# A change to a kernel

A Trainium2 kernel in raw Bass. Each change is traced through the code before it is run; then its result is given, and at the end why.

## The inputs

From the reference program:

~~~python
D_MODEL = 1024
BATCH = 1
SEQ = 512
DEPTH = 1
CHUNK = 64
Q_BLOCK = 128
NORM_EPS = 1e-5
POOL_WIDTH = D_MODEL // 2
POOL_WINDOWS = (2, 4, 8, 16)
POOL_GROUPS = len(POOL_WINDOWS)
POOL_GROUP_DIM = POOL_WIDTH // POOL_GROUPS
DIFF_HEADS = 4
DIFF_HEAD_DIM = 64
DIFF_V_DIM = 2 * DIFF_HEAD_DIM
DIFF_WIDTH = DIFF_HEADS * DIFF_V_DIM
QK_WIDTH = DIFF_HEADS * 2 * DIFF_HEAD_DIM
MIX_WIDTH = POOL_WIDTH + DIFF_WIDTH
IN_WIDTH = POOL_WIDTH + 2 * QK_WIDTH + DIFF_WIDTH
ROT_DIM = DIFF_HEAD_DIM // 4
ROPE_THETA = 500000.0
MEM_LEN = 256
X_HEADS = 4
X_HEAD_DIM = D_MODEL // X_HEADS
N_EXPERTS = 32
TOP_K = 4
D_EXPERT = D_MODEL
SWIGLU_ALPHA = 1.702
SWIGLU_LIMIT = 7.0
EXPERT_BLOCK = 128
HEAD_DIM = 64
RWKV_HEADS = 12
RWKV_WIDTH = RWKV_HEADS * HEAD_DIM
DECAY_LORA = 64
ICLR_LORA = 64
GATE_LORA = 128
ATTN_GROUPS = ((128, 1), (512, 4), (2048, 16))
HEADS_PER_GROUP = 4
ATTN_HEADS = HEADS_PER_GROUP * len(ATTN_GROUPS)
ATTN_WIDTH = ATTN_HEADS * HEAD_DIM
ATTN_BLOCK = 128
def setup_inputs(seed=0):
    out = dict(first_inputs(seed))
    for name, value in second_inputs(seed + 1).items():
        if name != "x":
            out[name + "_2"] = value
    return out
def setup_inputs(seed=0):
    import zlib
    import numpy as np
    out = dict(_drawn_inputs(seed))
    spreads = {}
    factors = {'lambda_k2': 5.774,
     'xattn_norm_g': 8.0,
     'mem_norm_g': 6.171,
     'b_gu': 32.221,
     'b_down': 35.615,
     'g_post_mix_2': 3.784,
     'w2_2': 8.0,
     'lnx_w_2': 4.282,
     'lnx_b_2': 8.0,
     'g_pre_ffn_2': 2.891,
     'g_post_ffn_2': 3.934,
     'ffn_norm_g': 4.378,
     'b_router': 6.622}
    for name, (base, spread) in spreads.items():
        noise = np.random.default_rng([zlib.crc32(name.encode()), seed]).standard_normal(out[name].shape)
        drawn = base * np.exp(spread * noise) if base else spread * noise
        out[name] = __import__('jax').numpy.asarray(drawn.astype(out[name].dtype))
    for name, factor in factors.items():
        out[name] = (out[name] * factor).astype(out[name].dtype)
    return out
~~~

## The kernel

This version passes the check below. Parts that the changes do not touch are left out, as marked.

~~~python
import math
from contextlib import ExitStack, nullcontext
import concourse.bass as bass
from concourse import mybir
from concourse.alu_op_type import AluOpType as ALU
F32 = mybir.dt.float32
F32R = mybir.dt.float32r
BF16 = mybir.dt.bfloat16
I32 = mybir.dt.int32
U32 = mybir.dt.uint32
ACT = mybir.ActivationFunctionType
AX = mybir.AxisListType
P = 128
D = 1024
KD = D // P
S = 512
NT = S // P
# ... lines 18 to 23 left out
HD = 64
# ... lines 25 to 28 left out
TOPK = 4
CAP = 128
RW = 768
RT = RW // P
# ... lines 33 to 94 left out
class Machine:
    def __init__(self, nc, ctx, dram, units):
        self.nc, self.dram, self.ctx = nc, dram, ctx
        self.ring = Ring(nc, ctx, units)
        self.psum = ctx.enter_context(nc.psum_tensor("psum", [P, 8, 512], F32))
        self.ps = [self.psum[:, i, :] for i in range(8)]
        self.X = ctx.enter_context(nc.sbuf_tensor("X", [P, NT, D], F32))
        self.cols = ctx.enter_context(nc.sbuf_tensor("cols", [P, NCOLS], F32))
        self.ident = ctx.enter_context(nc.sbuf_tensor("ident", [P, P], F32))
# ... lines 104 to 111 left out
    def sem(self, name):
        return self.ctx.enter_context(self.nc.semaphore(name))
# ... lines 114 to 119 left out
        o, _ = COLS[name]
        return self.cols[:, o + i:o + i + n]
    def const(self, name, more=0):
        o, n = CONST[name]
        return self.dram["consts"][:, o:o + n + more]
    def row(self, name, part=P):
# ... lines 126 to 129 left out
        self.sem, self.base = m.named(name)
        self.m, self.name = m, name
    def at(self, n):
        return self.base + n
    def end(self, n):
        self.m.counts[self.name] = self.base + n
def stage_signals(m, *names):
    return [Signal(m, n) for n in names]
def norm(m, st, src, nt, eps, xn, width=D, row=None, gate=None, dst=None, parts=None, scale=None, shift=None,
         spill=None, out=None, split=None):
    nc, ps = m.nc, m.ps
    tmp = st.enter_context(nc.sbuf_tensor(m.name("norm_stats"), [P, 4, nt], F32))
    squares, mean, root, scaled, turned, loaded, rowed, stored, whole, rounded = stage_signals(
        m, "norm_squares", "norm_mean", "norm_root", "norm_scaled", "norm_turned", "row_loaded",
        "norm_rowed", "norm_stored", "norm_whole", "norm_rounded")
# ... lines 145 to 251 left out
        self.m, self.first, self.widths = m, m.ring.next_use + ahead, widths
# ... lines 253 to 255 left out
        self.rounded, self.ready = stage_signals(m, "weights_rounded", "weights_split")
# ... lines 257 to 261 left out
        ring, (u, w, high, low) = self.m.ring, self.parts_of(i)
        act.wait_ge(ring.landed[u % NSLOT], 16 * (u // NSLOT + 1))
        before = self.places[i][1] if i in self.places else i - 2
# ... lines 265 to 277 left out
        ring = self.m.ring
# ... lines 279 to 288 left out
    def end(self, n):
        self.rounded.end(n), self.ready.end(n)
def split_tile(m, w, x, ktiles, j, bank, n=S, column=None):
# ... lines 292 to 300 left out
def split_tiles(m, pe, w, x, ktiles, tiles, i, done, n=S, banks=8):
# ... lines 302 to 305 left out
    done, freed, loaded, angle, sines, roped, pooled, partner, pool_out, y_rounded = stage_signals(
        m, "tile_done", "tile_freed", "tables_loaded", "angle_step", "sines", "rot_done", "pooled", "partner_used", "pool_done",
        "y_rounded")
# ... lines 309 to 434 left out
def diff_attention(m, st, qk, v, neglam, y, mod, split):
    nc, ps = m.nc, m.ps
    N = DH * NT
    sb = lambda name, shape: st.enter_context(nc.sbuf_tensor(name, shape, F32))
# ... lines 439 to 441 left out
    loaded, scored, maxed, expd, combined, turned, turned_out, made, out_copied, vs, os_, oturn, y_rounded, squared = stage_signals(
# ... lines 443 to 573 left out
    done, freed, fetched, squares, mean, root, scaled, turned, rounded = stage_signals(
        m, "tile_done", "tile_freed", "tokens_loaded", "norm_squares", "norm_mean", "norm_root", "norm_scaled", "norm_turned",
        "norm_rounded")
# ... lines 577 to 652 left out
    done, freed, squares, mean, root, scaled, turned, rounded, parted = stage_signals(
        m, "tile_done", "tile_freed", "norm_squares", "norm_mean", "norm_root", "norm_scaled", "norm_turned", "norm_rounded", "x_parted")
# ... lines 655 to 776 left out
def cross_attention(m, st, q, kT, vm, o, split):
# ... lines 778 to 780 left out
    sb = lambda name, shape: st.enter_context(nc.sbuf_tensor(name, shape, F32))
    p, pT, stat = sb("x_probs", [P, 4, MEM]), sb("x_probs_T", [P, 2, MT, S]), sb("x_stats", [P, N, 4])
    o_high, o_low = o
    scored, maxed, expd, combined, turned, turned_out, made, out_copied, vs, biased, o_rounded = stage_signals(
# ... lines 785 to 872 left out
class SplitBiases:
# ... lines 874 to 876 left out
        self.loaded, self.step = stage_signals(m, "biases_loaded", "small_step")
    def load(self, act):
        m, full, loaded = self.m, self.full, self.loaded
        for i in range(3):
            act.dma_start(full[E * i:E * i + E, :], m.dram["b_gu"]).then_inc(loaded.sem, 16)
    def split(self, pool):
        Q, full, bias, loaded, step = self.m.nc.gpsimd, self.full, self.bias, self.loaded, self.step
# ... lines 884 to 897 left out
def experts(m, st, lists, members, late, bias, eye, table, hidden):
    nc, ps, ring = m.nc, m.ps, m.ring
    sb = lambda name, shape, dt=F32: st.enter_context(nc.sbuf_tensor(name, shape, dt))
# ... lines 901 to 909 left out
        h_rounded, h_split, down_done, y_copied, y_stored, sel_g_ready, rounded, ready, onehot, listed = stage_signals(
            m, "index_ready", "x_gathered", "x_turned", "x_rounded", "x_ready", "gu_done", "gate_ready", "gu_freed", "sigmoid_done",
            "h_step", "h_ready", "h_turned", "h_rounded", "h_split", "down_done", "y_copied", "y_stored", "sel_gu_ready",
            "weights_rounded", "weights_split", "rank_onehot", "listed")
# ... lines 914 to 1161 left out
def moe_exit(m, members, bias, eye, flag, dense, gates, slots, table, table_over, hidden, place, x, scale, shift, rr, Z, split):
# ... lines 1163 to 1165 left out
    at = lambda kb, name, shape, dt=F32: place.at(kb, f"exit_{name}", shape, dt)
# ... lines 1167 to 1187 left out
    added, weighed, squares, mean, root, scaled, turned, whole_made, rounded, over_added, diagonal, summed, cleared, dense_turned, dense_copied, shifted, over_tables = stage_signals(
        m, "experts_added", "row_weighed", "norm_squares", "norm_mean", "norm_root", "norm_scaled", "norm_turned",
        "norm_whole", "norm_rounded", "over_added", "gate_diagonal", "rows_summed", "over_cleared", "turned",
        "turned_copied", "shifted", "over_tables")
    landed = [Signal(m, f"fetched{i}") for i in range(N)]
    over_landed = [Signal(m, f"fetched_over{i}") for i in range(4)]
    rows, rows_over = (z.rearrange("e s d -> (e s) d") for z in (table, table_over))
# ... lines 1195 to 1200 left out
    with nc.Block() as block:
# ... lines 1202 to 1319 left out
        def _(act):
# ... lines 1321 to 1349 left out
            def high_parts(t):
                for h in range(2):
                    made = (whole_made, shifted)[h]
# ... lines 1353 to 1373 left out
        def _(dve):
# ... lines 1375 to 1438 left out
            def low_parts(t):
                for h in range(2):
                    dve.wait_ge(rounded.sem, rounded.at(2 * t + h + 1))
                    made = (whole_made, shifted)[h]
# ... lines 1443 to 1463 left out
class Modulation:
    def __init__(self, m, st, out, half):
        self.m, self.out, self.half = m, out, half
        sb = lambda name, shape: st.enter_context(m.nc.sbuf_tensor(m.name(name), shape, F32))
        self.silu_c, self.row, self.ones = sb("silu_c", [P, KD, 32]), sb("mod_row", [P, 2, UC]), sb("mod_ones", [P, 1])
        self.silu, self.made, self.copied, self.turned, self.step, self.cleared = stage_signals(
            m, "silu_done", "mod_made", "mod_copied", "mod_turned", "mod_step", "mod_cleared")
# ... lines 1471 to 1478 left out
        m, T = self.m, self.m.nc.tensor
# ... lines 1480 to 1497 left out
    def copy(self, act, i):
        if i < self.UNITS:
            act.wait_ge(self.made.sem, self.made.at(i + 1))
            self.m.nc.scalar.copy(self.row[:, i % 2, :], self.m.ps[7][:, 0:UC]).then_inc(self.copied.sem, 1)
# ... lines 1502 to 1512 left out
def project_attention(m, st, x, split, qk, v, Z, rr, masks, kept_X):
    nc, ps = m.nc, m.ps
    sb = lambda name, shape, dt=F32: st.enter_context(nc.sbuf_tensor(name, shape, dt))
    rot, cs, sn, t1, t2 = sb("rot2", [P, P]), sb("cos2", [P, S]), sb("sin2", [P, S]), sb("rot2_a", [P, S]), sb("rot2_b", [P, S])
    done, freed, loaded, step, partner, roped = stage_signals(
        m, "tile_done", "tile_freed", "tables_loaded", "rope_step", "partner_used", "rot_done")
    X_stored, masks_loaded, scaled = stage_signals(m, "X_stored", "row_loaded", "norm_scaled")
# ... lines 1520 to 1598 left out
def dilated_attention(m, st, qk, v, oT, kept, masks, mod, split, room):
    nc, ps = m.nc, m.ps
    N = 2 * NT
    sb = lambda name, shape, dt=F32: st.enter_context(nc.sbuf_tensor(name, shape, dt))
# ... lines 1603 to 1606 left out
    scored, masked, maxed, expd, combined, turned, turned_out, made, out_copied, vs, stored = stage_signals(
# ... lines 1608 to 1618 left out
    before = [sum(parts[:i]) for i in range(N + 1)]
# ... lines 1620 to 1736 left out
def rwkv_inputs(m, st, x, split, R, K, V, KA, B, wend, pg, bonus):
    nc, ps = m.nc, m.ps
    sb = lambda name, shape, dt=F32: st.enter_context(nc.sbuf_tensor(name, shape, dt))
    wa, sq, sums = sb("low_rank_in", [P, S]), sb("kk_squares", [P, S]), sb("bonus_sums", [P, 2, S])
    factor, keep_mu, keep_k = sb("key_factor", [P, S]), sb("keep_mu", [P, 20]), sb("keep_k", [P, RT])
    w2a2, heads, reset = sb("w2a2", [P, RW]), sb("heads", [P, P]), sb("reset", [P, S])
    sw, cs, before, a, W, Winv, Wprev, t1 = [m.X[:, i // 2, i % 2 * S:(i % 2 + 1) * S] for i in range(8)]
    loaded, done, scaled, low_rank, shifted, tanhed, rated, factored, scanned, parted, squared, rooted, raised, product, \
        summed, totalled, kept, weighed, step, pair_done, even_stored, odd_stored = stage_signals(
            m, "tables_loaded", "tile_done", "tile_freed", "low_rank_done", "shifted", "tanh_done", "rates_done", "rates_scaled",
            "scanned", "x_parted", "kk_squared", "kk_rooted", "decay_raised", "bonus_product", "kk_summed", "bonus_summed",
            "rows_summed", "row_weighed", "rwkv_step", "pair_done", "norm_stored", "rows_stored")
# ... lines 1749 to 1755 left out
    with nc.Block() as block:
# ... lines 1757 to 1760 left out
        def _(pe):
# ... lines 1762 to 1765 left out
            def bonus_sums(j):
# ... lines 1767 to 1769 left out
                T.matmul(ps[7][:, :], heads[:, :], t1, start=True, stop=True).then_inc(totalled.sem, 1)
# ... lines 1771 to 1798 left out
        def _(pool):
            Q = nc.gpsimd
            for j in range(RT):
                pool.wait_ge(scanned.sem, scanned.at(j + 1))
                Q.tensor_tensor(before, cs, sw, ALU.subtract).then_inc(parted.sem, 1)
                pool.wait_ge(factored.sem, factored.at(j + 1))
                pool.wait_ge(raised.sem, raised.at(3 * j + 2))
                Q.tensor_tensor(a, a, Winv, ALU.mult).then_inc(weighed.sem, 1)
        @block.scalar
        def _(act):
            act.dma_start(w2a2[:, :], m.dram["w2a2"]).then_inc(loaded.sem, 16)
            act.dma_start(heads[:, :], m.const("heads")).then_inc(loaded.sem, 16)
# ... lines 1811 to 1834 left out
            def square(i, j):
                act.wait_ge(shifted.sem, shifted.at(i + 1))
                A.activation(sq[:, :], K[:, j, :], ACT.Square, scale=m.col("k_k", j)).then_inc(squared.sem, 1)
            def root(j):
                act.wait_ge(summed.sem, summed.at(j + 1))
                A.activation(sq[:, :], ps[6][:, :], ACT.Sqrt).then_inc(rooted.sem, 1)
            act.wait_ge(step.sem, step.at(2))
            split.round(act, 1)
            for i, (kind, j) in enumerate(RWKV_TILES):
                first = j % 2 == 0
# ... lines 1845 to 1880 left out
        def _(dve):
# ... lines 1882 to 1896 left out
            def keys(j, unit):
                k, ka, b = K[:, j, :], KA[:, j, :], B[:, j, :]
                dve.wait_ge(rooted.sem, rooted.at(j + 1))
# ... lines 1900 to 1928 left out
            for i, (kind, j) in enumerate(RWKV_TILES):
                first = j % 2 == 0
# ... lines 1931 to 1956 left out
    scanned.end(RT), parted.end(RT), squared.end(RT), rooted.end(RT), raised.end(3 * RT), product.end(RT), summed.end(RT), totalled.end(RT)
    kept.end(RT), weighed.end(RT), pair_done.end(RT), even_stored.end(8 * RT), odd_stored.end(8 * RT)
def recurrence(m, st, R, K, V, KA, B, wend, pg, bonus, y, room, split):
    nc, ps = m.nc, m.ps
    ring = m.ring.buf[:, :, :].rearrange("p a b -> p (a b)")
# ... lines 1962 to 1968 stand in the diff
        return z.rearrange(f"p ({' '.join(n)}) -> p {' '.join(n)}", **dict(zip(n[:-1], shape[:-1])))
    def carve(base, key, *shape):
        n = math.prod(shape)
        o = used[key]
        used[key] += n
        assert used[key] <= base.shape[1]
        return shaped(base[:, o:o + n], shape)
    def placed(kbytes, *shape):
# ... lines 1977 to 1984 stand in the diff
    RB, RK = [carve(ring, "slots", 2, H12, HD) for _ in range(2)]
    BV, H, SA = [carve(ring, "slots", RT, P) for _ in range(3)]
    tmp = carve(ring, "slots", RT, HD)
    assert used["slots"] <= first
    tok = [[placed(o, RT, P) for o in at] for at in ((0, 3, 15, 18), (21, 9, 12, 24))]
    GT = placed(27, 2, RT, HD)
    levels, level1t, up, upeq, eye = (carve(x, "x", 6, HD), carve(x, "x", HD), carve(x, "x", HD), carve(x, "x", HD), carve(x, "x", HD))
    ST, Y = carve(x, "x", 3, RT, HD), carve(x, "x", 2, RT, HD)
    yt, c_ = carve(x, "x", RT, P), carve(x, "x", RT, P)
# ... lines 1994 to 2012 stand in the diff
    def number(table, *name):
        table[name] = len(table)
    for t in range(NT + 1):
        if t < NT:
            for par in range(2):
                number(a_no, "A", t, par)
                number(d_no, "AT", t, par)
            for i in range(4):
                for h in range(2):
                    number(a_no, "tok", t, i, h)
            for kind in ("BK", "RB", "RK"):
                for par in range(2):
                    number(d_no, kind, t, par)
            for h in range(2):
                number(a_no, "BV", t, h)
        if t >= 2:
            for h in range(2):
                number(a_no, "yT", t - 2, h)
# ... lines 2031 to 2038 stand in the diff
                    number(d_no, "SA", t - 1, l // 2, par)
            if t >= 2 and l == 0:
                for h in range(2):
                    number(d_no, "gate", t - 2, h)
            if t > 0 and l in (1, 3) and (t < NT or l == 1):
                number(d_no, "ST", t - 1, l // 2)
            if t > 0 and l == LV - 1:
                for c in range(2):
                    number(a_no, "Y", t - 1, c)
                    number(d_no, "Y", t - 1, c)
        if t < NT:
            for h in range(2):
                number(a_no, "H", t, h)
# ... lines 2052 to 2057 left out
    a_done = lambda *name: a_freed.at(a_no[name] + 1)
    d_done = lambda *name: d_freed.at(d_no[name] + 1)
    cuts = lambda t, l, par: joined.at(2 * (t * LV + l) + par + 1)
    with nc.Block() as block:
        @block.sync
        def _(sp):
            for dst, name, n in ((levels, "levels", 6), (level1t, "level1t", 1), (up, "up", 1), (upeq, "upeq", 1), (eye, "ident", 1)):
                src = m.const(name).rearrange("p (l n) -> p l n", l=n)
                dst = dst if n > 1 else dst.unsqueeze(1)
                for r in side:
                    sp.dma_start(dst[r, :, :], src[r, :, r]).then_inc(loaded.sem, 16)
            for z in bonus_stored:
                sp.wait_ge(z.sem, z.at(0))
            sp.dma_start(g2[:, :], m.dram["g2"]).then_inc(spilled.sem, 16)
            sp.dma_start(bonus_in[:, :, :].rearrange("p j s -> p (j s)"), bonus).then_inc(spilled.sem, 16)
            sp.wait_ge(a_freed.sem, a_done("GT", NT - 1, 1))
            sp.wait_ge(d_freed.sem, d_done("XT", NT - 1, LV - 1, G - 1))
            m.ring.hold = m.ring.next_use + ahead
            m.ring.load(sp, 0)
        @block.tensor
        def _(pe):
            T = nc.tensor
            def act_bank(*name):
                n = a_no[name]
                if n >= 4:
                    pe.wait_ge(a_freed.sem, a_freed.at(n - 3))
                return ps[n % 4]
            def dve_bank(*name):
                n = d_no[name]
                if n >= 4:
                    pe.wait_ge(d_freed.sem, d_freed.at(n - 3))
                return ps[4 + n % 4]
            def over_tokens(banks, left, right, t, filled):
                for j in range(RT):
                    for par, r in enumerate(side):
                        for c, rows in enumerate(side):
                            s = slice(t * P + c * HD, t * P + c * HD + HD)
                            last = T.matmul(banks[par][rows, j * HD:(j + 1) * HD], left[r, j, s], right[r, j, s], start=True, stop=True)
# ... lines 2096 to 2125 stand in the diff
                    pe.wait_ge(a_freed.sem, a_done("GT", t, 1))
                if t == 0 and c == 0:
                    pe.wait_ge(step.sem, step.at(1))
                else:
                    pe.wait_ge(d_freed.sem, d_done("ST", t if c else t - 1, 1 - c))
                banks = [dve_bank("SA", t, c, par) for par in range(2)]
                for j in range(RT):
                    for par, r in enumerate(side):
                        last = T.matmul(banks[par][rows, j * HD:(j + 1) * HD], GT[r, c, j, :], ST[r, now, j, :], start=True, stop=True)
                        if j == RT - 1:
                            last.then_inc(d_filled.sem, 1)
            def states(t, c):
                rows = side[c]
                pe.wait_ge(d_freed.sem, d_done("SA", t, c, 1))
# ... lines 2140 to 2145 left out
                last.then_inc(d_filled.sem, 1)
            def outputs(t):
                pe.wait_ge(d_freed.sem, d_done("SA", t, 1, 1))
                for par, r in enumerate(side):
# ... lines 2150 to 2155 left out
                    last.then_inc(a_filled.sem, 1)
                banks = [dve_bank("Y", t, par) for par in range(2)]
                for j in range(RT):
                    for par, r in enumerate(side):
# ... lines 2160 to 2162 left out
                        if j == RT - 1:
                            last.then_inc(d_filled.sem, 1)
            def gates(t):
                if t == 0:
                    pe.wait_ge(spilled.sem, spilled.at(32))
                for h in range(2):
# ... lines 2169 to 2172 left out
                    last.then_inc(d_filled.sem, 1)
            def turn(t):
                pe.wait_ge(scaled.sem, scaled.at(t + 1))
                for h in range(2):
# ... lines 2177 to 2179 left out
                    last.then_inc(a_filled.sem, 1)
            def after_level(t, l):
                if t == 0:
                    return
                if l in (0, 2):
                    answers(t - 1, l // 2)
                elif l in (1, 3):
                    if (t, l) != (NT, 3):
                        states(t - 1, l // 2)
                else:
                    outputs(t - 1)
            for t in range(NT):
                over_tokens([act_bank("A", t, par) for par in range(2)], KA, B, t, a_filled)
                over_tokens([dve_bank("AT", t, par) for par in range(2)], B, KA, t, d_filled)
                for i, z in enumerate((KA, B, K, V)):
                    for h in range(2):
# ... lines 2196 to 2198 left out
                        last.then_inc(a_filled.sem, 1)
                for kind, left, right in (("BK", K, KA), ("RB", B, R), ("RK", K, R)):
                    over_tokens([dve_bank(kind, t, par) for par in range(2)], left, right, t, d_filled)
                pe.wait_ge(a_freed.sem, a_done("tok", t, 3, 1))
                pe.wait_ge(d_freed.sem, d_done("BK", t, 1))
                for h in range(2):
                    bank = act_bank("BV", t, h)
                    for q in range(3):
                        j = 3 * h + q
                        for par, r in enumerate(side):
                            for rows in side:
                                last = T.matmul(bank[rows, q * P + par * HD:q * P + par * HD + HD], BK[rows, 6 * par + j, :],
                                                tok[t % 2][3][rows, j, r], start=True, stop=True)
# ... lines 2212 to 2225 stand in the diff
                for h in range(2):
                    bank = act_bank("H", t, h)
                    for q in range(3):
                        j = 3 * h + q
                        for par, r in enumerate(side):
                            for rows in side:
                                last = T.matmul(bank[rows, q * P + par * HD:q * P + par * HD + HD], XT[rows, 6 * par + j, :],
                                                BV[rows, j, r], start=True, stop=True)
                    last.then_inc(a_filled.sem, 1)
                banks = [act_bank("GT", t, c) for c in range(2)]
                for j in range(RT):
                    for c, rows in enumerate(side):
                        for par, r in enumerate(side):
                            last = T.matmul(banks[c][r, j * HD:(j + 1) * HD], tok[t % 2][0][rows, j, r], XT[rows, 6 * par + j, :],
                                            start=True, stop=True)
                        if j == RT - 1:
                            last.then_inc(a_filled.sem, 1)
# ... lines 2243 to 2250 left out
        def _(act):
            def copy(dst, view, *name):
                n = a_no[name]
                act.wait_ge(a_filled.sem, a_filled.at(n + 1))
                nc.scalar.copy(dst, view(ps[n % 4])).then_inc(a_freed.sem, 1)
            def outputs(t):
                if t > 0:
                    act.wait_ge(varied.sem, varied.at(t))
                for par in range(2):
                    copy(Y[:, par, :, :], as6, "Y", t, par)
            def squares(t):
                act.wait_ge(centred.sem, centred.at(t + 1))
                nc.scalar.activation(Y.rearrange("p a j v -> p (a j v)"), yt.rearrange("p j v -> p (j v)"), ACT.Square).then_inc(squared.sem, 1)
            def roots(t):
                act.wait_ge(varied.sem, varied.at(t + 1))
                nc.scalar.activation(stat[:, 3, :], stat[:, 2, :], ACT.Sqrt).then_inc(rooted.sem, 1)
            def affine(t):
                if t > 0:
                    act.wait_ge(parted.sem, parted.at(2 * t))
                for h in range(2):
                    n = a_no["yT", t, h]
                    act.wait_ge(a_filled.sem, a_filled.at(n + 1))
# ... lines 2273 to 2276 left out
                    ins.then_inc(a_freed.sem, 1)
            def high_parts(t):
                for h in range(2):
                    act.wait_ge(d_freed.sem, d_done("gate", t, h))
                    nc.scalar.copy(half(y_high, h)[:, :, t * P:(t + 1) * P], half(c_, h)).then_inc(rounded.sem, 1)
            for t in range(NT):
                for par in range(2):
                    if t > 0:
                        act.wait_ge(joined.sem, cuts(t - 1, LV - 1, 1))
                    copy(heads(Am, par), as6, "A", t, par)
                for i in range(4):
                    for h in range(2):
                        copy(half(tok[t % 2][i], h), as3, "tok", t, i, h)
                if t >= 2:
                    roots(t - 2)
                for h in range(2):
                    copy(half(BV, h), as3, "BV", t, h)
                if t >= 2:
# ... lines 2295 to 2301 stand in the diff
                    outputs(t - 1)
                    act.wait_ge(d_freed.sem, d_done("SA", t - 1, 1, 1))
                for h in range(2):
                    copy(half(H, h), as3, "H", t, h)
                for c in range(2):
                    copy(GT[:, c, :, :], as6, "GT", t, c)
# ... lines 2308 to 2313 left out
            squares(NT - 1)
            roots(NT - 1)
            affine(NT - 1)
            high_parts(NT - 1)
        @block.gpsimd
        def _(pool):
# ... lines 2320 to 2326 stand in the diff
            pool.wait_ge(loaded.sem, loaded.at(160))
            for t in range(NT):
# ... lines 2329 to 2340 stand in the diff
        @block.vector
        def _(dve):
            Z = nc.vector
            k = [1]
            def step_(ins):
                k[0] += 1
                ins.then_inc(step.sem, 1)
                dve.wait_ge(step.sem, step.at(k[0]))
            def bank(*name):
# ... lines 2350 to 2357 stand in the diff
                    dve.wait_ge(a_freed.sem, a_done("H", t, 1))
                for par in range(2):
                    Z.scalar_tensor_tensor(SA4[side[c], :, par, :], as6(bank("SA", t, c, par))[side[c], :, :], -1.0, H4[side[c], :, par, :],
                                           ALU.mult, ALU.subtract).then_inc(d_freed.sem, 1)
            def states(t, c):
                n = 2 * t + c
                step_(Z.tensor_tensor(tmp, as6(bank("ST", t, c)), ST[:, n % 3, :, :], ALU.add))
                Z.tensor_tensor(ST[:, (n + 1) % 3, :, :], tmp, wend[:, :, n:n + 1].to_broadcast([P, RT, HD]), ALU.mult).then_inc(d_freed.sem, 1)
            y12, y4 = yt.rearrange("p j (a v) -> p (j a) v", a=2), yt.rearrange("p j (a v) -> p j a v", a=2)
            squares = Y.rearrange("p a j v -> p (a j v)").rearrange("p (h v) -> p h v", h=H12)
            over = lambda z: z.unsqueeze(2).to_broadcast([P, H12, HD])
            def outputs(t):
                if t > 0:
                    dve.wait_ge(a_filled.sem, a_filled.at(a_no["yT", t - 1, 1] + 1))
                dve.wait_ge(a_freed.sem, a_done("Y", t, 1))
                for par in range(2):
                    Z.tensor_tensor(y4[:, :, par, :], as6(bank("Y", t, par)), Y[:, par, :, :], ALU.add).then_inc(d_freed.sem, 1)
                dve.wait_ge(d_freed.sem, d_done("Y", t, 1))
                step_(Z.tensor_reduce(stat[:, 0, :], y12, AX.X, ALU.add))
                step_(Z.tensor_scalar(stat[:, 1, :], stat[:, 0, :], 1.0 / HD, None, ALU.mult))
                Z.tensor_tensor(y12, y12, over(stat[:, 1, :]), ALU.subtract).then_inc(centred.sem, 1)
            def variances(t):
                dve.wait_ge(squared.sem, squared.at(t + 1))
                step_(Z.tensor_reduce(stat[:, 0, :], squares, AX.X, ALU.add))
                Z.tensor_scalar(stat[:, 2, :], stat[:, 0, :], 1.0 / HD, GN_EPS, ALU.mult, ALU.add).then_inc(varied.sem, 1)
            def scales(t):
                dve.wait_ge(rooted.sem, rooted.at(t + 1))
                step_(Z.reciprocal(stat[:, 4, :], stat[:, 3, :]))
                Z.tensor_tensor(y12, y12, over(stat[:, 4, :]), ALU.mult).then_inc(scaled.sem, 1)
            def gates(t):
                s = slice(t * P, (t + 1) * P)
                if t == 0:
                    dve.wait_ge(spilled.sem, spilled.at(32))
                for h in range(2):
                    dve.wait_ge(a_freed.sem, a_done("yT", t, h))
                    Z.tensor_tensor(half(c_, h), half(c_, h), half(bonus_in, h)[:, :, s], ALU.add).then_inc(gated.sem, 1)
                for h in range(2):
                    z = as3(bank("gate", t, h))
                    dve.wait_ge(gated.sem, gated.at(2 * t + h + 1))
                    Z.tensor_tensor(half(c_, h), half(c_, h), z, ALU.mult).then_inc(d_freed.sem, 1)
            def low_parts(t):
                s = slice(t * P, (t + 1) * P)
                for h in range(2):
                    dve.wait_ge(rounded.sem, rounded.at(2 * t + h + 1))
                    Z.tensor_tensor(half(y_low, h)[:, :, s], half(c_, h), half(y_high, h)[:, :, s].bitcast(F32), ALU.subtract).then_inc(parted.sem, 1)
            def after_level(t, l):
                if t == 0:
                    return
                if l in (0, 2):
                    answers(t - 1, l // 2)
                elif l in (1, 3):
                    if (t, l) != (NT, 3):
                        states(t - 1, l // 2)
                else:
                    outputs(t - 1)
# ... lines 2413 to 2417 left out
            for t in range(NT):
                for par in range(2):
                    step_(Z.tensor_tensor(heads(XT, par), as6(bank("AT", t, par)), six(level1t), ALU.mult))
                    Z.tensor_tensor(heads(XT, par), six(eye), heads(XT, par), ALU.subtract).then_inc(d_freed.sem, 1)
                if t >= 2:
                    variances(t - 2)
                for kind, dst, mask in (("BK", BK, up), ("RB", RB[:, t % 2, :, :], upeq), ("RK", RK[:, t % 2, :, :], upeq)):
                    for par in range(2):
                        Z.tensor_tensor(heads(dst, par), as6(bank(kind, t, par)), six(mask), ALU.mult).then_inc(d_freed.sem, 1)
                    if t >= 2 and kind == "BK":
                        scales(t - 2)
                for l in range(LV):
                    if t >= 2 and l == 1:
                        gates(t - 2)
# ... lines 2432 to 2448 stand in the diff
            variances(NT - 2)
            scales(NT - 2)
            for l in range(LV):
                if l == 1:
                    gates(NT - 2)
                if l == 2:
                    low_parts(NT - 2)
                after_level(NT, l)
            variances(NT - 1)
            split.head(dve)
            scales(NT - 1)
            gates(NT - 1)
# ... lines 2461 to 2467 stand in the diff
    nc, ps = m.nc, m.ps
    sb = lambda name, shape, dt=F32: st.enter_context(nc.sbuf_tensor(name, shape, dt))
    sig, sums = sb("gate_sigmoids", [P, 4, S]), sb("merged", [P, 2, S])
    wb, oT = m.X[:, 0:2, :], m.X[:, 2, :].rearrange("p (k s) -> p k s", k=2)
    M_high, M_low = M
    loaded, done, sigmoid, freed, step, rounded, parted = stage_signals(
        m, "tables_loaded", "tile_done", "rates_done", "tile_freed", "rwkv_step", "x_rounded", "x_parted")
    with nc.Block() as block:
# ... lines 2476 to 2480 left out
        def _(pe):
            for u in range(4):
                for i, (xs, kt) in enumerate(((y, RT), (x, KD), (x, KD))):
                    w = split.take(pe, kt)
                    for j in range(2):
# ... lines 2486 to 2490 left out
                        split_tile(m, w, xs, kt, j, 2 * i + j).then_inc(done.sem, 1)
# ... lines 2492 to 2518 left out
        def _(dve):
            V = nc.vector
            split.rest(dve, 1)
            for u in range(4):
# ... lines 2523 to 2534 left out
                for j in range(2):
                    dve.wait_ge(rounded.sem, rounded.at(2 * u + j + 1))
                    V.tensor_tensor(M_low[:, 2 * u + j, :], sums[:, j, :], M_high[:, 2 * u + j, :].bitcast(F32),
                                    ALU.subtract).then_inc(parted.sem, 1)
    rounded.end(8), parted.end(8)
    loaded.end(32), done.end(32), sigmoid.end(16), freed.end(16), step.end(8)
def ffn_in(m, x, split, F, s, row, F_parts, weights):
    nc, ps = m.nc, m.ps
    done, silu, freed, row_made, rounded, parted = stage_signals(m, "tile_done", "silu_done", "tile_freed", "row_loaded", "x_rounded", "x_parted")
    split.end(KF)
    ahead = Split(m, weights, ahead=KF)
    with nc.Block() as block:
# ... lines 2547 to 2572 left out
        def _(dve):
            nc.vector.tensor_copy(row[:, :], m.psum[:, 2:4, :].rearrange("p a b -> p (a b)")).then_inc(row_made.sem, 1)
            for i in range(KF):
                if i + 1 < KF:
                    split.rest(dve, i + 1)
                else:
                    ahead.rest(dve, 0)
                    dve.wait_ge(rounded.sem, rounded.at(1))
                    nc.vector.tensor_tensor(F_parts[1][:, 0, :, :], F[:, 0:2, :], F_parts[0][:, 0, :, :].bitcast(F32),
                                            ALU.subtract).then_inc(parted.sem, 1)
# ... lines 2583 to 2587 left out
def ffn_out(m, F, F_parts, split, row, z, sink, stat, out):
    nc, ps = m.nc, m.ps
    F_high, F_low = F_parts
    done, rounded, parted, squares, mean, root, gated, added, stored = stage_signals(
# ... lines 2592 to 2594 left out
    with nc.Block() as block:
# ... lines 2596 to 2643 left out
        def _(dve):
            V = nc.vector
            for u in range(1, N):
                split.rest(dve, u)
                dve.wait_ge(rounded.sem, rounded.at(u))
                V.tensor_tensor(F_low[:, u % 2, :, :], F[:, 2 * u:2 * u + 2, :],
                                F_high[:, u % 2, :, :].bitcast(F32), ALU.subtract).then_inc(parted.sem, 1)
            def add(t, h):
                dve.wait_ge(gated.sem, gated.at(2 * t + h + 1))
# ... lines 2653 to 2668 left out
def split_token_tile(m, w, x, ktiles, t, bank, first, c=0):
# ... lines 2670 to 2672 left out
        for n, (xs, part) in enumerate(parts):
# ... lines 2674 to 2682 left out
        for n, (xs, ws) in enumerate(((xk[0], w[0]), (xk[0], w[1]), (xk[1], w[0]))):
# ... lines 2684 to 2689 left out
class Room:
    def __init__(self, m, st, name, kbytes, base=None):
        self.m, self.base = m, m.nc.sbuf_base if base is None else base
        if st is not None:
            st.enter_context(m.nc.sbuf_tensor(name, [P, kbytes * 256], F32))
    def at(self, kbytes, name, shape, dt=F32):
        return self.m.nc.alloc_sbuf_tensor_at(self.m.name(name), [P] + list(shape), dt, offset=self.base + int(kbytes * 1024))
# ... lines 2697 to 2700 left out
def project_and_norm(m, M, split, weights, kept_X, gate, next_gate, scale, shift, parts, place):
    nc, ps = m.nc, m.ps
    row, whole, xn, sink, stat = place
    high, low = parts
    done, loaded, gate_turned, row_made, squares, mean, root, gated, added, scaled, turned, whole_made, rounded = stage_signals(
# ... lines 2706 to 2834 left out
        self.sf, self.so, self.of = place(0, "slots_f", [NT, TOPK]), place(0.125, "slots_pair", [2, NT, TOPK]), place(0.375, "over", [1])
        self.step, = stage_signals(m, "small_step")
    def make(self, dve):
        V, (idf, oh, rank, tot, gates, slots, flag), sf, so, of = self.m.nc.vector, self.tables, self.sf, self.so, self.of
# ... lines 2839 to 2861 left out
def project_and_route(m, o, split, place, top, hidden):
    nc, ps = m.nc, m.ps
    eye, gates, members = top
    xn, hT = [place(4 * i, "xn", [D]) for i in range(2)], [place(8 + 4 * i, "hT", [KD, P]) for i in range(2)]
    row, sink, wr, br = place(16, "row", [D]), place(20, "sink", [2, 512], BF16), place(22, "w_router", [KD, E]), place(23, "b_router", [E])
# ... lines 2867 to 3057 left out
def first_norm(m, st, xn, parts, scale, split, neglam):
    nc, ps = m.nc, m.ps
    sb = lambda name, shape: st.enter_context(nc.sbuf_tensor(name, shape, F32))
    rows, tmp, stat = sb("lambda_rows", [P, 2, 2, HD]), sb("lambda_tmp", [P, 4]), sb("norm_stats", [P, 4, NT])
# ... lines 3062 to 3065 left out
    first = []
# ... lines 3067 to 3159 left out
def program(nc, dram, upto=99):
    with ExitStack() as ctx:
        m = Machine(nc, ctx, dram, plan(dram))
        neglam = ctx.enter_context(nc.sbuf_tensor("neglam", [P, 1], F32))
# ... lines 3164 to 3175 left out
        with ExitStack() as st:
# ... lines 3177 to 3179 left out
            with ExitStack() as st2:
# ... lines 3181 to 3183 left out
                with ExitStack() as st3:
                    first = first_norm(m, st3, xn, x, m.col("attn_norm_g", 0, 8), split, neglam[:, :])
# ... lines 3186 to 3206 left out
        with ExitStack() as st:
# ... lines 3208 to 3217 left out
            eye, gates, slots = top.at(0, "eye", [E + 1]), top.at(0.25, "gates", [2, NT, TOPK]), top.at(0.375, "slots", [2, NT, TOPK], I32)
# ... lines 3219 to 3233 left out
        table = nc.dram_tensor("expert_table", (E, CAP, D), F32).ap()
        table_over = nc.dram_tensor("expert_table_over", (E, S - CAP, D), F32).ap()
# ... lines 3236 to 3342 left out
def layout(inputs):
# ... lines 3344 to 3356 left out
    rows = {"lambdas": lam}
# ... lines 3358 to 3381 left out
~~~

## The check

Each version is built for the chip and then run in the instruction-level simulator with its race detector on. The run must end, and the outputs must be finite and agree with the reference within bounds. A version can fail by a data race, a semaphore race, a deadlock, NaN or inf, wrong values, a read of memory that it has not written, or a refusal by the build. The simulator fills memory that was never written with NaN and refuses most reads of bytes that still belong to an earlier tile. The race detector takes semaphore waits and drains, with what follows from them, as order. Queue order serves between TensorE's matmuls and transposes, except in the row-tile case below; on another engine it does not order a compute instruction's write after an earlier compute instruction's read, whatever the distance. It also counts as data races, when nothing orders them, two engines on one PSUM bank and 32-partition quadrant, reads included; two matmuls from different row tiles of one tiling mode into one bank and quadrant; and two Pool instructions in which different Q7 cores both read or both write the same 16 partitions, the cores being counted from each operand's start partition. A wait on an engine's compute instruction covers its earlier compute instructions. Most reads of SBUF or PSUM bytes last written under another tensor's name are refused, padding included.

## Change 1, to the kernel above

~~~diff
--- before.py
+++ after.py
@@ -1962,7 +1962,7 @@
     x = m.X[:, :, :].rearrange("p t d -> p (t d)")
     first, ahead = m.ring.next_use % NSLOT * SLOT, 3
     used = {"slots": 0, "first": first, "x": 0}
-    H12, G, LV = 12, 4, 5
+    H12, G, LV = 12, 3, 5
     names = "abcd"
     def shaped(z, shape):
         n = names[:len(shape)]
@@ -1977,8 +1977,8 @@
         o = kbytes * 256
         return shaped(room[:, o:o + math.prod(shape)], shape)
     assert first == (NSLOT - 1) * SLOT
-    Am, U = [carve(ring, "first", H12, HD) for _ in range(2)]
-    X, BK, XT = [carve(ring, "slots", H12, HD) for _ in range(3)]
+    Am, U = carve(ring, "first", H12, HD), carve(ring, "first", RT, P)
+    X, BK, XT = carve(ring, "slots", RT, P), carve(ring, "slots", H12, HD), carve(ring, "slots", H12, HD)
     Em = carve(ring, "slots", 2, H12, HD)
     assert used["slots"] <= (ahead - 1) * SLOT
     used["slots"] = (ahead - 1) * SLOT
@@ -1994,19 +1994,19 @@
     sb = lambda name, shape: st.enter_context(nc.sbuf_tensor(name, shape, F32))
     g2, bonus_in, stat = sb("g2", [P, RW]), sb("bonus", [P, RT, S]), sb("y_stats", [P, 5, H12])
     y_high, y_low = y
-    loaded, spilled, a_filled, a_freed, d_filled, d_freed, started, joined, step, centred, squared, varied, rooted, scaled, gated, rounded, \
+    loaded, spilled, a_filled, a_freed, d_filled, d_freed, joined, step, centred, squared, varied, rooted, scaled, gated, rounded, \
         parted = stage_signals(
-            m, "tables_loaded", "bonus_loaded", "act_filled", "act_freed", "dve_filled", "dve_freed", "inverse_started", "level_cut", "rwkv_step",
+            m, "tables_loaded", "bonus_loaded", "act_filled", "act_freed", "dve_filled", "dve_freed", "level_cut", "rwkv_step",
             "y_centred", "y_squared", "y_variance", "y_rooted", "y_scaled", "y_gated", "y_rounded", "y_parted")
     bonus_stored = stage_signals(m, "norm_stored", "rows_stored")
     half = lambda z, h: z[:, 3 * h:3 * h + 3, :]
     side = [slice(0, HD), slice(HD, P)]
     heads = lambda z, par: z[:, 6 * par:6 * par + 6, :]
-    group = lambda z, g: z[:, 3 * g:3 * g + 3, :]
+    pairs = lambda z, g: z[:, 2 * g:2 * g + 2, :]
     six = lambda z: z.unsqueeze(1).to_broadcast([P, 6, HD])
     as6 = lambda bank: bank[:, 0:6 * HD].rearrange("p (q s) -> p q s", q=6)
     as3 = lambda bank: bank[:, 0:3 * P].rearrange("p (q s) -> p q s", q=3)
-    by3 = lambda bank: bank[:, 0:3 * HD].rearrange("p (q s) -> p q s", q=3)
+    as2 = lambda bank: bank[:, 0:2 * P].rearrange("p (q s) -> p q s", q=2)
     def sided(z, l, s):
         return z.rearrange("p (b s w) -> p b s w", s=2, w=2 << l)[:, :, s, :]
     a_no, d_no = {}, {}
@@ -2031,8 +2031,7 @@
         for l in range(LV):
             for g in range(G if t < NT else 0):
                 number(a_no, "U", t, l, g)
-                if l < LV - 1:
-                    number(d_no, "X", t, l, g)
+                number(a_no, "X", t, l, g)
                 number(d_no, "XT", t, l, g)
             if t > 0 and l in (0, 2):
                 for par in range(2):
@@ -2096,30 +2095,36 @@
                         if j == RT - 1:
                             last.then_inc(filled.sem, 1)
             def cut_product(t, l, g):
-                pe.wait_ge(joined.sem, cuts(t, l, g // 2))
+                pe.wait_ge(joined.sem, cuts(t, l, min(g, 1)))
                 if l == 0:
-                    pe.wait_ge(d_freed.sem, d_done("AT", t, g // 2))
+                    pe.wait_ge(d_freed.sem, d_done("AT", t, min(g, 1)))
                 else:
                     pe.wait_ge(d_freed.sem, d_done("XT", t, l - 1, g))
                 bank = act_bank("U", t, l, g)
-                for q in range(3):
-                    for rows in side:
-                        last = T.matmul(bank[rows, q * HD:(q + 1) * HD], Em[rows, l % 2, 3 * g + q, :], XT[rows, 3 * g + q, :],
-                                        start=True, stop=True)
+                for q in range(2):
+                    for p, out in enumerate(side):
+                        for c, rows in enumerate(side):
+                            h = 4 * g + 2 * q + p
+                            last = T.matmul(bank[out, q * P + c * HD:q * P + c * HD + HD], Em[rows, l % 2, h, :], XT[rows, h, :],
+                                            start=True, stop=True)
                 last.then_inc(a_filled.sem, 1)
-            def half_columns(bank, left, right, g, l, s):
-                for q in range(3):
-                    for rows in side:
-                        out = bank[rows, q * 32:(q + 1) * 32].rearrange("p (b w) -> p b w", w=2 << l)
-                        last = T.matmul(out, left[rows, 3 * g + q, :], sided(right[rows, 3 * g + q, :], l, s), start=True, stop=True)
-                return last
+            def turned_inverse(t, l, g):
+                bank = act_bank("X", t, l, g)
+                for q in range(2):
+                    h = 4 * g + 2 * q
+                    last = T.transpose(bank[:, q * P:(q + 1) * P], XT[:, h:h + 2, :].rearrange("p h s -> p (h s)"), m.ident[:, :])
+                last.then_inc(a_filled.sem, 1)
             def joined_products(t, l, g):
-                pe.wait_ge(a_freed.sem, a_done("U", t, l, g))
-                if l == 0:
-                    pe.wait_ge(started.sem, started.at(2 * (2 * t + g // 2) + 2))
-                if l < LV - 1:
-                    half_columns(dve_bank("X", t, l, g), U, X, g, l, 0).then_inc(d_filled.sem, 1)
-                half_columns(dve_bank("XT", t, l, g), X, U, g, l, 1).then_inc(d_filled.sem, 1)
+                pe.wait_ge(a_freed.sem, a_done("X", t, l, g))
+                bank = dve_bank("XT", t, l, g)
+                for q in range(2):
+                    for c, out in enumerate(side):
+                        for p, rows in enumerate(side):
+                            s = slice(c * HD, c * HD + HD)
+                            o = (2 * q + p) * 32
+                            last = T.matmul(bank[out, o:o + 32].rearrange("p (b w) -> p b w", w=2 << l), X[rows, 2 * g + q, s],
+                                            sided(U[rows, 2 * g + q, s], l, 1), start=True, stop=True)
+                last.then_inc(d_filled.sem, 1)
             def answers(t, c):
                 rows, now = side[c], (2 * t + c) % 3
                 if c == 0:
@@ -2212,14 +2217,15 @@
                     last.then_inc(a_filled.sem, 1)
                 if t >= 2:
                     turn(t - 2)
-                for i in range(LV * G + 2):
+                for i in range(LV * G + 1):
                     if i < LV * G:
                         cut_product(t, i // G, i % G)
-                    if i >= 2:
-                        joined_products(t, (i - 2) // G, (i - 2) % G)
-                        if (i - 2) % G == G - 1:
-                            after_level(t, (i - 2) // G)
-                            if t >= 2 and i == G + 1:
+                        turned_inverse(t, i // G, i % G)
+                    if i >= 1:
+                        joined_products(t, (i - 1) // G, (i - 1) % G)
+                        if i % G == 0:
+                            after_level(t, i // G - 1)
+                            if t >= 2 and i == G:
                                 gates(t - 2)
                 pe.wait_ge(d_freed.sem, d_done("XT", t, LV - 1, G - 1))
                 pe.wait_ge(a_freed.sem, a_done("BV", t, 1))
@@ -2295,7 +2301,8 @@
                     affine(t - 2)
                 for l in range(LV):
                     for g in range(G):
-                        copy(group(U, g), by3, "U", t, l, g)
+                        copy(pairs(U, g), as2, "U", t, l, g)
+                        copy(pairs(X, g), as2, "X", t, l, g)
                     if t >= 2 and l == 1:
                         high_parts(t - 2)
                 if t > 0:
@@ -2320,7 +2327,7 @@
             Q = nc.gpsimd
             def cut(t, l, par):
                 if l >= 2:
-                    pool.wait_ge(a_filled.sem, a_filled.at(a_no["U", t, l - 2, 2 * par + 1] + 1))
+                    pool.wait_ge(a_filled.sem, a_filled.at(a_no["U", t, l - 2, par + 1] + 1))
                 elif t > 0:
                     pool.wait_ge(a_filled.sem, a_filled.at(a_no["U", t - 1, LV - 1, G - 1] + 1))
                 Q.tensor_tensor(heads(Em[:, l % 2, :, :], par), heads(Am, par), six(levels[:, l + 1, :]), ALU.mult).then_inc(joined.sem, 1)
@@ -2329,12 +2336,6 @@
                 for par in range(2):
                     pool.wait_ge(a_freed.sem, a_done("A", t, par))
                     cut(t, 0, par)
-                    if t > 0:
-                        pool.wait_ge(d_filled.sem, d_filled.at(d_no["XT", t - 1, LV - 1, G - 1] + 1))
-                    n = 2 * (2 * t + par)
-                    Q.tensor_tensor(heads(X, par), heads(Am, par), six(levels[:, 0, :]), ALU.mult).then_inc(started.sem, 1)
-                    pool.wait_ge(started.sem, started.at(n + 1))
-                    Q.tensor_tensor(heads(X, par), six(eye), heads(X, par), ALU.subtract).then_inc(started.sem, 1)
                 for l in range(1, LV):
                     for par in range(2):
                         cut(t, l, par)
@@ -2350,8 +2351,8 @@
                 n = d_no[name]
                 dve.wait_ge(d_filled.sem, d_filled.at(n + 1))
                 return ps[4 + n % 4]
-            made = lambda bank, l: bank[:, 0:3 * 32].rearrange("p (q b w) -> p q b w", q=3, w=2 << l)
-            side_of = lambda z, g, l, s: group(z, g).rearrange("p q (b s w) -> p q b s w", s=2, w=2 << l)[:, :, :, s, :]
+            made = lambda bank, l: bank[:, 0:4 * 32].rearrange("p (q b w) -> p q b w", q=4, w=2 << l)
+            side_of = lambda z, g, l, s: z[:, 4 * g:4 * g + 4, :].rearrange("p q (b s w) -> p q b s w", s=2, w=2 << l)[:, :, :, s, :]
             SA4, H4 = (z.rearrange("p j (a v) -> p j a v", a=2) for z in (SA, H))
             def answers(t, c):
                 if c == 0:
@@ -2432,17 +2433,8 @@
                     if t >= 2 and l == 3:
                         low_parts(t - 2)
                     for g in range(G):
-                        if l < LV - 1:
-                            z = bank("X", t, l, g)
-                            dve.wait_ge(d_filled.sem, d_filled.at(d_no["XT", t, l, g] + 1))
-                            if l == 0:
-                                dve.wait_ge(started.sem, started.at(2 * (2 * t + g // 2) + 2))
-                            else:
-                                dve.wait_ge(d_freed.sem, d_done("X", t, l - 1, g))
-                            xs = side_of(X, g, l, 0)
-                            Z.tensor_tensor(xs, xs, made(z, l), ALU.subtract).then_inc(d_freed.sem, 1)
                         z = bank("XT", t, l, g)
-                        dve.wait_ge(d_freed.sem, d_done("XT", t, l - 1, g) if l else d_done("AT", t, g // 2))
+                        dve.wait_ge(d_freed.sem, d_done("XT", t, l - 1, g) if l else d_done("AT", t, min(g, 1)))
                         xs = side_of(XT, g, l, 1)
                         Z.tensor_tensor(xs, xs, made(z, l), ALU.subtract).then_inc(d_freed.sem, 1)
                     after_level(t, l)
@@ -2461,7 +2453,7 @@
             low_parts(NT - 1)
             step.end(k[0])
     loaded.end(160), spilled.end(32), a_filled.end(NA), a_freed.end(NA), d_filled.end(ND), d_freed.end(ND)
-    started.end(4 * NT), joined.end(2 * LV * NT), centred.end(NT), squared.end(NT), varied.end(NT), rooted.end(NT), scaled.end(NT)
+    joined.end(2 * LV * NT), centred.end(NT), squared.end(NT), varied.end(NT), rooted.end(NT), scaled.end(NT)
     gated.end(2 * NT), rounded.end(2 * NT), parted.end(2 * NT)
     m.ring.hold = len(m.ring.units)
 def merge(m, st, y, x, split, kept_oT, M):
~~~

### Trace

1. The hunks, in order.
 - `G` goes from 4 to 3.
 - `U` and `X` become `[RT, P]` carves (6 x 128 = 768 words). `Am`, `BK` and `XT` keep 12 x 64 = 768.
 - The `started` signal goes. `group` becomes `pairs`, and `by3` becomes `as2`.
 - `a_no` now numbers "X" after each "U" (banks 0 to 3). `d_no` loses "X" (banks 4 to 7).
 - PE: `cut_product` writes U with heads of a pair on partition halves. `turned_inverse` is new. `joined_products` is rewritten and makes only XT.
 - The PE loop has lag 1 instead of 2.
 - ACT copies U and X.
 - Pool: the cut's wait index changes, and the two `X` starts go.
 - DVE: `made` and `side_of` take four heads, and the X update goes.
 - The `started.end` call goes.

2. Carves: does any slot grow? `Am` and `U` take 768 + 768 in "first", as before. `X`, `BK` and `XT` take 3 x 768, as before. No growth, so both asserts see the same totals.

3. Numbering against issue order. For t=0, l=0 the numbers are U0, X0, U1, X1, U2, X2. PE issues `cut_product` then `turned_inverse` for i=0, 1, 2, and ACT copies `pairs(U, g)` then `pairs(X, g)`: the same order. On the DVE side PE issues XT g=0 at i=1, g=1 at i=2 and g=2 at i=3. Then `if i % G == 0` calls `after_level(t, 0)`, and `gates` follows at `i == G`. `d_no` has XT x 3, SA, gate. At the last trip, i=15, `joined_products(t, 4, 2)` is followed by `after_level(t, 4)`, whose "Y" numbers come after all U and X of l=4. The orders agree.

4. Can the bank waits cycle? `act_bank` waits `a_freed.at(n - 3)`, four copies back. At i=1, U1 and X1 need only earlier copies, some of them copies that predate level 0. ACT's copies of U and X need only `a_filled` in the same order. `joined_products` at i waits `a_done("X", t, l, g)` for group i-1, already issued. `cut_product(t, 1, 0)` at i=3 waits `d_done("XT", t, 0, 0)`, whose product went out at i=1. No cycle appears.

5. The waits removed with `started`. They guarded the Pool's making of `X`; now `X` is first written by ACT's copy of the transposed bank, and `joined_products` waits that copy's `a_freed`. The wait on the later X copy also covers U, since a wait on ACT's compute instruction covers its earlier compute instructions. For a rewrite of `X` group g at level l, ACT waits `a_filled` of U and X at l. PE issued those after `d_done("XT", t, l - 1, g)`, which follows the completed joined product that read the old X and U. The rewrite is ordered.

6. Which heads does a group cover? g=0 is heads 0 to 3, g=1 is 4 to 7, g=2 is 8 to 11. Halves made by DVE or Pool are heads 0 to 5 and 6 to 11. `min(g, 1)` asks half 0 for g=0 and half 1 for g=1, 2; half 1 comes later on the same engine, so g=1's heads 4 and 5 are covered. In the Pool cut, `par + 1` waits U of g=1 for half 0 (heads up to 7) and g=2 for half 1. Both readers of the old `Em` parity slot are complete.

7. Does DVE's write of XT collide with the transpose that reads it? `turned_inverse(t, l, g)` is issued before `joined_products(t, l, g)`, which waits the ACT copy of that transpose. DVE waits that joined product's `d_filled`. Ordered.

8. Values and shapes. The transpose takes `[128, (2 heads, 64)]`, giving head p on partitions 64p and chunk half c at column 64c. U lands with `bank[out, q * P + c * HD ...]`, out = side[p], the same layout. `joined_products` contracts partitions of head p and writes chunk half c, at columns o = (2q+p) x 32, so four heads take 128 columns. `made` reads 4 x 32 as `q=4`, matching four heads in `side_of`. `X.T` times `U` is XT times U, the earlier product. The algebra holds, and `as2` reads 256 columns, all written.

9. Now the row tiles. In `cut_product`, for q=0:
 `for p, out in enumerate(side): for c, rows in enumerate(side):` `T.matmul(bank[out, ...], Em[rows, ...], XT[rows, ...])`.
 The row tile is set by the start partition of the operands, and the column tile by the output's start partition, as the Trainium skill states in its tensor engine page. With K=64 and M=64 the trips are:
 - p=0, c=0: rows 0 to 63, out 0 to 63, columns 0 to 63.
 - p=0, c=1: rows 64 to 127, out 0 to 63, columns 64 to 127.
 - p=1, c=0: rows 0 to 63, out 64 to 127.
 - p=1, c=1: rows 64 to 127, out 64 to 127.
 The first two use row tiles 0 and 64 of one tiling mode and both write quadrants 0 and 1 of one bank, with no wait between them.

10. Question: does queue order or the disjoint columns save that pair? The Trainium skill's PSUM page says that different row tiles may not access one bank at the same time and that software must synchronise them; it records collisions between two TensorE writes from different row tiles of one mode into one bank and quadrant. Disjoint columns do not help, as the unit is bank by quadrant. The check likewise excepts row tiles from queue order. The only semaphore action is `last.then_inc(a_filled.sem, 1)` after all eight, and no PE wait sits within the loop. The pair stays unordered.

11. Contrast with the other products: did earlier code pair row tile and quadrant one to one? The old `cut_product` wrote `bank[rows, ...]` from `Em[rows, ...]`, so row tile 0 met only quadrants 0 and 1. `over_tokens` crosses row and column halves, but writes `banks[par]` with operands at `r` of the same par, one row tile per bank. "GT" does the same through `banks[c]`. The new loop breaks that pairing.

12. `joined_products` has the same form: `bank[out, o:o + 32]` with `X[rows, ...]`. For c=0, p=0 and p=1 give rows 0 and 64 into out 0 to 63 of one bank. It is a second instance, on every group. `turned_inverse` uses the full 128 rows, so its two transposes share one tile.

13. Weighing. Numbering, waits, shapes and values close. The row-tile conflict occurs at t=0, l=0, g=0 in the first U bank, on every schedule, and before any output forms. No refusal by the build is seen: operand starts 0 and 64 are legal tile positions, and the transpose is fp32 into PSUM. The forecast is a data race reported on the U bank, between matmuls of different row tiles.

Verdict before the run: it fails with a data race (chance of passing: 4 in 100).

### Result

The version failed with a data race.

~~~text
PsumBankConflict: PSUM bank conflict (core 0): PE WRITE(psum) and the earlier PE WRITE(psum) both use PSUM bank 0, partitions 0-31, and nothing orders them: the earlier instruction is PE instruction #8859 and engine PE is only synchronized with PE instructions through #8786. PSUM collision: two Tensor Engine matmuls from different row tiles (stationary operands at SBUF partitions 0 and 64, tiling mode 64x64) write the same PSUM bank quadrant (partitions 0-63 and 0-63) without ordering. The PE array runs different row tiles of one tiling mode concurrently; on trn2 this is NRT error 1004 (PSUM_COLLISION) at 4 or more fp32 columns per matmul and silently wrong sums at 1-2 columns.
Prior Instruction I-9281 :  PE Matmult wait:S[act_freed]>=9 out=[dt.float32@psum_set:[[4096, 64], [1, 64]]] in=[dt.float32@weight_ring_set+1536:[[12288, 64], [1, 64]], dt.float32@weight_ring_set+2304:[[12288, 64], [1, 64]]] start_tensor_calc=True stop_tensor_calc=True tile_size=(64, 64) tile_position=(0, 0) 
Current Instruction I-9282 :  PE Matmult out=[dt.float32@psum_set+64:[[4096, 64], [1, 64]]] in=[dt.float32@weight_ring_set+787968:[[12288, 64], [1, 64]], dt.float32@weight_ring_set+788736:[[12288, 64], [1, 64]]] start_tensor_calc=True stop_tensor_calc=True tile_size=(64, 64) tile_position=(64, 0) 
~~~

## Trying a fix

Steps 9 and 12 found this fault: I-9281 is `cut_product`'s trip p=0, c=0 at tile position (0, 0), and I-9282 is c=1 at (64, 0), both in bank 0. Both product loops need a completion wait between row tiles.

~~~diff
--- before.py
+++ after.py
@@ -1995,7 +1995,7 @@
     g2, bonus_in, stat = sb("g2", [P, RW]), sb("bonus", [P, RT, S]), sb("y_stats", [P, 5, H12])
     y_high, y_low = y
-    loaded, spilled, a_filled, a_freed, d_filled, d_freed, joined, step, centred, squared, varied, rooted, scaled, gated, rounded, \
+    loaded, spilled, a_filled, a_freed, d_filled, d_freed, crossed, joined, step, centred, squared, varied, rooted, scaled, gated, rounded, \
         parted = stage_signals(
-            m, "tables_loaded", "bonus_loaded", "act_filled", "act_freed", "dve_filled", "dve_freed", "level_cut", "rwkv_step",
+            m, "tables_loaded", "bonus_loaded", "act_filled", "act_freed", "dve_filled", "dve_freed", "inverse_started", "level_cut", "rwkv_step",
             "y_centred", "y_squared", "y_variance", "y_rooted", "y_scaled", "y_gated", "y_rounded", "y_parted")
     bonus_stored = stage_signals(m, "norm_stored", "rows_stored")
@@ -2095,4 +2095,9 @@
                         if j == RT - 1:
                             last.then_inc(filled.sem, 1)
+            crossings = [0]
+            def cross(ins):
+                crossings[0] += 1
+                ins.then_inc(crossed.sem, 1)
+                pe.wait_ge(crossed.sem, crossed.at(crossings[0]))
             def cut_product(t, l, g):
                 pe.wait_ge(joined.sem, cuts(t, l, min(g, 1)))
@@ -2102,10 +2107,12 @@
                     pe.wait_ge(d_freed.sem, d_done("XT", t, l - 1, g))
                 bank = act_bank("U", t, l, g)
-                for q in range(2):
-                    for p, out in enumerate(side):
-                        for c, rows in enumerate(side):
+                for c, rows in enumerate(side):
+                    for q in range(2):
+                        for p, out in enumerate(side):
                             h = 4 * g + 2 * q + p
                             last = T.matmul(bank[out, q * P + c * HD:q * P + c * HD + HD], Em[rows, l % 2, h, :], XT[rows, h, :],
                                             start=True, stop=True)
+                    if c == 0:
+                        cross(last)
                 last.then_inc(a_filled.sem, 1)
             def turned_inverse(t, l, g):
@@ -2118,11 +2125,13 @@
                 pe.wait_ge(a_freed.sem, a_done("X", t, l, g))
                 bank = dve_bank("XT", t, l, g)
-                for q in range(2):
-                    for c, out in enumerate(side):
-                        for p, rows in enumerate(side):
+                for p, rows in enumerate(side):
+                    for q in range(2):
+                        for c, out in enumerate(side):
                             s = slice(c * HD, c * HD + HD)
                             o = (2 * q + p) * 32
                             last = T.matmul(bank[out, o:o + 32].rearrange("p (b w) -> p b w", w=2 << l), X[rows, 2 * g + q, s],
                                             sided(U[rows, 2 * g + q, s], l, 1), start=True, stop=True)
+                    if p == 0:
+                        cross(last)
                 last.then_inc(d_filled.sem, 1)
             def answers(t, c):
@@ -2454,5 +2463,5 @@
             step.end(k[0])
     loaded.end(160), spilled.end(32), a_filled.end(NA), a_freed.end(NA), d_filled.end(ND), d_freed.end(ND)
-    joined.end(2 * LV * NT), centred.end(NT), squared.end(NT), varied.end(NT), rooted.end(NT), scaled.end(NT)
+    crossed.end(2 * LV * G * NT), joined.end(2 * LV * NT), centred.end(NT), squared.end(NT), varied.end(NT), rooted.end(NT), scaled.end(NT)
     gated.end(2 * NT), rounded.end(2 * NT), parted.end(2 * NT)
     m.ring.hold = len(m.ring.units)
~~~

Each bank now gets all products of row tile 0, then a wait on the last of them, then row tile 64. Outputs and columns stay the same. The new count is two crossings per group, 2 x 5 x 3 x 4 = 120, and PE alone raises and awaits it in issue order, so no cycle arises. The transposes and other printed products keep one row tile per bank quadrant. A later fault hidden by the early stop, or the semaphore's naming, remains the smaller risk. Chance of passing: 86 in 100.

The patched version passed the check.

The run confirms that ordering the row tiles by completion removes the reported conflict, and that the rest of the change passes; the patched version was not run on a chip. The patch cures the fault and keeps the change, but gives up the overlap of the two row tiles in both loops. "Both product loops need a completion wait" is too strong: a separate bank for each row tile would also serve. The wait in `joined_products` was not tested alone.

## Why change 1 failed

The rule that decides the case is in the Trainium skill's PSUM page and in the check: different row tiles of one tiling mode may not write one bank and quadrant unordered, and disjoint columns do not help. Before the change, `half_columns` protected the joined products as `bank[rows, ...]` protected the cut products: operands and output shared one partition half. A chip would be harmed too: each matmul in `cut_product` has 64 columns, and the page records error 1004 at 4 or more.

The trace in hindsight. The verdict before the run was right. Step 9 decided it by listing the four trips of q=0; step 10 closed the escape through disjoint columns. Step 13's "at t=0, l=0, g=0 in the first U bank" fits bank 0: by the printed numbering, A takes 2 numbers, tok 8 and BV 2, so U0 has number 12, and 12 % 4 is 0; its wait is `a_freed` at 9, as printed. The failing run stopped before step 12's second instance in `joined_products`; the patched version orders it as well.

To carry over. When a change regroups matmuls that contract over fewer than 128 partitions so that the operands' row tile varies inside one output bank, list operand start, output partitions and bank for each trip, and check that no two row tiles of one tiling mode meet in one bank and quadrant without a wait.
